# A change to a kernel

A Trainium2 kernel in raw Bass. Each change is traced through the code before it is run; then its result is given, and at the end why.

## The inputs

From the reference program:

~~~python
D_MODEL = 2048
BATCH = 1
SEQ = 256
DEPTH = 2
PLE_DIM = 256
EPS = 1e-6
RW_HEAD_DIM = 64
RW_WIDTH = D_MODEL // 4
RW_HEADS = RW_WIDTH // RW_HEAD_DIM
RW_DECAY_RANK = 32
RW_AAA_RANK = 32
RW_GATE_RANK = 96
RW_LN_EPS = 64e-5
RW_COLS = 3 * RW_WIDTH + RW_DECAY_RANK + RW_AAA_RANK + RW_GATE_RANK
GD_HEAD_DIM = 128
GD_WIDTH = 3 * D_MODEL // 8
GD_HEADS = GD_WIDTH // GD_HEAD_DIM
GD_CONV = 5
GD_CHUNK = 64
GD_COLS = 4 * GD_WIDTH + 4 * GD_HEADS
ML_V_DIM = 128
ML_QK_DIM = 64
ML_WIDTH = D_MODEL - RW_WIDTH - GD_WIDTH
ML_HEADS = ML_WIDTH // ML_V_DIM
ML_CHUNK = 64
ML_GATE_CAP = 15.0
ML_COLS = 2 * ML_HEADS * ML_QK_DIM + 2 * ML_WIDTH + 4 * ML_HEADS
N_IN = RW_COLS + GD_COLS + ML_COLS
D_FF = 11 * D_MODEL // 4
FFN_CONV = 3
kernel_name = "hybrid_rwkv7_gdn_mlstm_encoder"
~~~

The reference program's inputs, by name, type and shape:

~~~text
x: float32 [1, 256, 2048]
p: float32 [2, 1, 256, 256]
norm_mix: float32 [2, 2048]
w_in: float32 [2, 2048, 7120]
rw_shift_mu: float32 [2, 2, 1696]
rw_w0: float32 [2, 2, 512]
rw_w2: float32 [2, 2, 32, 512]
rw_a0: float32 [2, 2, 512]
rw_a2: float32 [2, 2, 32, 512]
rw_g2: float32 [2, 96, 512]
rw_k_k: float32 [2, 512]
rw_k_a: float32 [2, 512]
rw_r_k: float32 [2, 8, 64]
rw_ln_g: float32 [2, 512]
rw_ln_b: float32 [2, 512]
gd_conv_w: float32 [2, 5, 2304]
gd_a_log: float32 [2, 2, 6]
gd_dt_bias: float32 [2, 2, 6]
gd_norm_g: float32 [2, 128]
ml_i_bias: float32 [2, 2, 6]
ml_f_bias: float32 [2, 2, 6]
ml_norm_g: float32 [2, 768]
w_out: float32 [2, 2048, 2048]
norm_ffn: float32 [2, 2048]
w_up: float32 [2, 2048, 11264]
ffn_conv_w: float32 [2, 3, 11264]
ffn_conv_b: float32 [2, 11264]
w_down: float32 [2, 5632, 2048]
norm_ple: float32 [2, 2048]
w_ple_gate: float32 [2, 2048, 2048]
w_ple_proj: float32 [2, 256, 2048]
norm_final: float32 [2048]
~~~

## The kernel

This version passes the check below. Parts that the changes do not touch are left out, as marked.

~~~python
from contextlib import ExitStack
import math
import concourse.bass as bass
from concourse import mybir
from concourse.bass import ds
F32 = mybir.dt.float32
F32R = mybir.dt.float32r
BF16 = mybir.dt.bfloat16
I16 = mybir.dt.int16
ALU = mybir.AluOpType
ACT = mybir.ActivationFunctionType
AX_X = mybir.AxisListType.X
P = 128
# ... lines 14 to 17 left out
def trunk(nc, x, p, norm_mix, w_in, rw_shift_mu, rw_w0, rw_w2, rw_a0, rw_a2, rw_g2, rw_k_k, rw_k_a,
# ... lines 19 to 26 left out
    RC = RW // P
# ... lines 28 to 30 left out
    MH = ml_i_bias.shape[2]
    MW = MH * P
    GP, MP = GH // 2, MH // 2
# ... lines 34 to 37 left out
    assert NT == 2 and GP == MP and rw_a2.shape[2] == RD and 2 * RD <= 64 and GH % 2 == 0 and MH % 2 == 0
# ... lines 39 to 45 left out
    assert MT_C0 + MT_W == N_IN
# ... lines 47 to 68 left out
    assert SL % RING == 0 and all(s % RING == 0 for s in (SL_OUT, SL_UP, SL_DOWN, SL_PLE, 2 * KSLOTS))
# ... lines 70 to 76 left out
    with ExitStack() as ctx:
        def mono(ap, k=None):
            return ap.rearrange("p a c -> p (a c)")
# ... lines 80 to 109 left out
        LEVELS = 7
        lev = [sb(f"lev{d}", [P, LEVELS, P], BF16) for d in range(2)]
# ... lines 112 to 119 left out
        pin = mono(heads[:, PT:PT + NT * PLE // P, :]).rearrange("p (t c) -> p t c", t=NT)
# ... lines 121 to 136 left out
        TN = [sb(f"TN{d}", [P, 4, P]) for d in range(2)]
        TT = [sb(f"TT{d}", [P, 4, P]) for d in range(2)]
        XS = [sb(f"XS{d}", [P, 4, P]) for d in range(2)]
# ... lines 140 to 146 left out
        assert arena + 2 * g_bytes <= place - 8 * D + 4 * RW
# ... lines 148 to 158 left out
        zmt = zpart(NT * MT_W).rearrange("p (t c) -> p t c", t=NT)
        w2sb = YB[0:2 * RD, 0, RW:3 * RW].rearrange("p (d c) -> p d c", d=2)
        g2sb = YB[0:RG, 1, RW:2 * RW]
        ew = [YB[:, 1, RW + 3 * T * d:RW + 3 * T * (d + 1)].rearrange("p (k t) -> p k t", k=3) for d in range(2)]
        ch = YB[:, 0, RW:RW + 6 * T].rearrange("p (k t) -> p k t", k=6)
        chg = UA[:, 0:2, :]
        ewg = [UA[:, 2 + 2 * j:4 + 2 * j, :] for j in range(2)]
        mln = UA[:, 6:9, :].rearrange("p k t -> p (k t)")[:, 0:MW]
        V1 = UA[:, 9:12, :].rearrange("p k t -> p (k t)")[:, 0:NT * 2 * (P + 2)]\
            .rearrange("p (j h c) -> p j h c", j=NT, h=2)
        mrow = [cs[d][0:MH, 0:T] for d in range(2)]
        msq = mono(KB[1][:, :, :]).rearrange("p (k c) -> p k c", c=P)
        uf = [XS[d][:, 2:4, :] for d in range(2)]
        S0 = [XS[d][:, 0:2, :] for d in range(2)]
        ufg = [scores[d][:, 0, 2:4, :] for d in range(2)]
        S0g = [scores[d][:, 0, 0:2, :] for d in range(2)]
        pT = XS[0][:, :, :].rearrange("p a c -> p (a c)").rearrange("p (k t) -> p k t", t=T)
        ps = [ctx.enter_context(nc.psum_tensor(f"ps{i}", [P, 512], F32)) for i in range(8)]
        NAMES = """consts masks h_in rows_in mixp_in pin_in proj_in nf_in row_free mixp_free w2_in mln_in
# ... lines 178 to 184 stand in the diff
            gd_ss gd_rstd gd_done
            ml_x ml_tanh ml_f ml_ln ml_g ml_rt ml_rows ml_back ml_backc ml_expm ml_sig ml_in ml_sc ml_mb ml_arg ml_d
            ml_dm ml_p ml_num ml_numc ml_ss ml_rstd ml_done
            yt_psum yt_hi yt_ready up_gact up_gconv up_silu up_vact up_vconv up_done p_turned pt_ready ple_psum ple_sig
            fin_out out_done""".split()
        S = {n: sem(n) for n in NAMES}
        block = ctx.enter_context(nc.Block())
# ... lines 192 to 198 stand in the diff
            return ap.unsqueeze(1).to_broadcast([ap.shape[0], n, ap.shape[1]])
        w_in_v = w_in.rearrange("l (k p) n -> l p k n", p=P)
        w_out_v = w_out.rearrange("l (k p) n -> l p k n", p=P)
        w_up_v = w_up.rearrange("l (k p) n -> l p k n", p=P)
        w_down_v = w_down.rearrange("l (k p) n -> l p k n", p=P)
        w_pg_v = w_ple_gate.rearrange("l (k p) n -> l p k n", p=P)
        ROW_SRC = (("norm0", lambda L: norm_mix[L].rearrange("(c p) -> c p", p=P), KT),
                   ("norm1", lambda L: norm_ffn[L].rearrange("(c p) -> c p", p=P), KT),
                   ("norm2", lambda L: norm_ple[L].rearrange("(c p) -> c p", p=P), KT),
                   ("mu", lambda L: rw_shift_mu[L, 0, 0:3 * RW].rearrange("(c p) -> c p", p=P), 3 * RC),
                   ("mu1", lambda L: rw_shift_mu[L, 1, 0:3 * RW].rearrange("(c p) -> c p", p=P), 3 * RC),
                   ("w0", lambda L: rw_w0[L].rearrange("d (c p) -> (d c) p", p=P), 2 * RC),
                   ("a0", lambda L: rw_a0[L].rearrange("d (c p) -> (d c) p", p=P), 2 * RC),
                   ("k_k", lambda L: rw_k_k[L].rearrange("(c p) -> c p", p=P), RC),
                   ("k_a", lambda L: rw_k_a[L].rearrange("(c p) -> c p", p=P), RC),
                   ("r_k", lambda L: rw_r_k[L].rearrange("(c h) j -> c (h j)", h=2), RC),
                   ("conv", lambda L: gd_conv_w[L].rearrange("k (c p) -> (k c) p", p=P), TAPS * 3 * GH),
                   ("fconv", lambda L: ffn_conv_w[L].rearrange("k (c p) -> (k c) p", p=P), FTAPS * 2 * FT),
                   ("fbias", lambda L: ffn_conv_b[L].rearrange("(c p) -> c p", p=P), 2 * FT),
# ... lines 218 to 241 left out
        def third(ap, k):
            return ap.rearrange("p (k c) -> p k c", k=k)
# ... lines 244 to 300 left out
        def _(pool):
# ... lines 302 to 320 left out
            for m in range(LEVELS):
                b = 1 << m
                for d in range(2):
                    cols = lev[d][:, m, :].rearrange("p (n w) -> p n w", w=2 * b)
# ... lines 325 to 332 left out
                    sel(lev[d][:, m, :], lev[d][:, m, :], ALU.not_equal, 0, [[-1, P]], 1, 1.0)
# ... lines 334 to 336 left out
            with pool.Fori(0, DEPTH) as L:
                with pool.Fori(0, GP) as i:
                    n = pool.snap(L * (2 * GP) + i * 2)
                    for d in range(2):
                        pool.wait_ge(S["gd_d"], n + (d + 1))
                        pool.tensor_tensor(scores[d][:, 0, :, :], scores[d][:, 0, :, :], bmid(negstrict[d][:], 4),
                                           ALU.mult)
                        pool.tensor_tensor(scores[d][:, 1, :, :], scores[d][:, 1, :, :], bmid(incl[d][:], 4),
                                           ALU.mult).then_inc(S["gd_dm"], 1)
                    for d in range(2):
                        pool.wait_ge(S["ml_d"], n + (d + 1))
                        dg = ml_diag(d)
                        for h in range(2):
                            pool.tensor_tensor(dg[h], dg[h], bmid(incl[d][:], 2), ALU.mult)
# ... lines 351 to 360 left out
        def _(pe):
# ... lines 362 to 366 left out
            def mm(o_, a, b, start, stop):
                return pe.matmul(o_, a, b, start=start, stop=stop, skip_group_check=True)
            def turn(o_, a):
                n = a.shape[0]
                return pe.transpose(o_, a, ident[0:n, 0:n])
            def slot_wait(base, slot):
                pe.wait_ge(S["lo_ready"], base + (RING + slot + 1))
            def product(o_, a, b, first, last):
                mm(o_, a[0], b[0], first, False)
                mm(o_, a[0], b[1], False, False)
                return mm(o_, a[1], b[0], False, last)
            def wparts(slot, kk, lo, n):
                return tuple(w[:, slot % RING, kk, lo:lo + n] for w in (whi, wlo))
            def turn_rows(src, psum_sem):
                for g in range(4):
                    for t in range(NT):
                        if psum_sem == "ut_psum" and g % 2 == 0:
                            pe.wait_ge(S[f"u_ready{t}"], uq + (g // 2 + 1))
                        for c in range(4):
                            last = turn(ps[2 * g + t][:, c * P:(c + 1) * P], src[:, t, (4 * g + c) * P:(4 * g + c + 1) * P])
# ... lines 387 to 394 left out
                            at_slot(i, k)
                        slot_wait(base, slot)
                        for t in range(NT):
                            for kk in range(KS):
                                c = KS * k + kk
                                last = product(ps[bank_of(i, t)][:, :], (hi[:, c, t * P:(t + 1) * P], lo[:, c, t * P:(t + 1) * P]),
                                               wparts(slot, kk, 0, 512), c == 0, c == kt - 1)
                        last.then_inc(S["slot_done"], 1)
                    if after:
                        after(i)
            def rw_prepare(c, n, stage):
                if stage == 0:
                    pe.wait_ge(S["rw_sq"], n + 1)
                    mm(ps[7][:, 0:T], headones[:], ch[:, 2, :], True, True).then_inc(S["rw_ssq"], 1)
                    for t in range(NT):
                        last = turn(ps[3][:, t * P:(t + 1) * P], ch[:, 0, t * P:(t + 1) * P])
                    last.then_inc(S["rw_vt"], 1)
                if stage == 1:
                    pe.wait_ge(S["rw_cf"], n + 1)
# ... lines 414 to 449 stand in the diff
                pe.wait_ge(S["rows_in"], L * ROWS_TOTAL + ROWS_TOTAL)
                for j in range(PT):
                    last = turn(ps[j // 4][:, (j % 4) * P:(j % 4 + 1) * P], prow[:, j, :])
                last.then_inc(S["par_turned"], 1)
                pe.wait_ge(S["par_ready"], L + 1)
                uq = pe.snap(L * 6)
                turn_rows(YB, "ut_psum")
                nb = pe.snap(L * NB)
                for i, (kind, b, c0, tiles) in enumerate(blocks):
                    if i >= 2:
                        pe.wait_ge(S["blk_evac"], nb + (i - 1))
                    g = 4 * (i % 2)
                    for k in range(KSLOTS):
                        slot = SL_IN + KSLOTS * i + k
                        if i == 0 and k % 2 == 0:
                            pe.wait_ge(S["ut_ready"], L * 24 + max(4, k + 2))
                        slot_wait(base, slot)
                        for c in range(len(tiles or ())):
# ... lines 468 to 483 left out
                for j in range(2):
                    for c in range(RC):
                        for d in range(2):
                            last = mm(ps[4 * j + c][:, d * T:(d + 1) * T], w2sb[RD * j:RD * (j + 1), d, c * P:(c + 1) * P],
# ... lines 488 to 490 left out
                for t in range(NT):
                    last = mm(ps[t][:, :], zlora[0:RG, 1, t * P:(t + 1) * P], g2sb, True, True)
                last.then_inc(S["gate_psum"], 1)
                def gate_sums():
                    pe.wait_ge(S["gd_gl"], L + 1)
                    for d in range(2):
                        for t in range(NT):
                            mm(ps[7][:, 2 * GH * t + GH * d:2 * GH * t + GH * d + GH], incl[d][:],
                               gates[:, 0, t, GH * d:GH * d + GH], True, True)
                    for t in range(NT):
                        last = mm(ps[7][:, 64 + 2 * GH * t:64 + 2 * GH * (t + 1)], ones[:], gates[:, 0, t, :], True, True)
                    last.then_inc(S["gd_cum"], 1)
                def rw_pair(c, more):
                    n = pe.snap(L * RC + c)
                    n2 = pe.snap(n * 2)
                    m2 = pe.snap(L * (2 * (RC + GP)) + c * 2)
                    pe.wait_ge(S["rw_vtc"], n + 1)
                    pe.wait_ge(S["rw_coefc"], n + 1)
                    for d in range(2):
                        pe.wait_ge(S["rw_ops"], n2 + (d + 1))
                        for h in range(2):
                            for t in range(NT):
                                for j in range(2):
                                    hp = slice(64 * h, 64 * h + 64)
                                    last = mm(ps[4 * d + 2 * h + t][:, j * T:(j + 1) * T], KB[d][hp, j, t * P:(t + 1) * P],
                                              AR[d][hp, t, :, :], True, True)
                        last.then_inc(S["rw_sc"], 1)
                    for d in range(2):
                        F = FIRST[d]
                        pe.wait_ge(S["rw_masked"], n2 + (d + 1))
                        for h in range(2):
                            mm(ps[4 * d + 3][:, 64 * h:64 * h + 64], scores[d][:, 2 * h + F, 0, :],
                               Vt[:, F, 64 * h:64 * h + 64], True, True)
# ... lines 524 to 536 stand in the diff
                                      True, True)
                        last.then_inc(S["rw_u"], 1)
                    for d in range(2):
                        F = FIRST[d]
                        pe.wait_ge(S["rw_uf"], n2 + (d + 1))
                        mm(ps[4 * d + 1][:, 0:P], KBt[d][:, 0, :], Vt[:, F, :], True, False)
                        mm(ps[4 * d + 1][:, 0:P], KBt[d][:, 1, :], uf[d][:, 0, :], False, True).then_inc(S["rw_state"], 1)
                    for d in range(2):
                        B = 1 - FIRST[d]
                        pe.wait_ge(S["rw_s0"], n2 + (d + 1))
                        mm(ps[4 * d + 2][:, 0:P], AR[d][:, B, 0, :], S0[d][:, 0, :], True, False)
                        for h in range(2):
                            last = mm(ps[4 * d + 2][:, 64 * h:64 * h + 64], scores[d][:, 2 * h + B, 0, :],
                                      Vt[:, B, 64 * h:64 * h + 64], False, h == 1)
                        last.then_inc(S["rw_pv2"], 1)
                    for d in range(2):
                        B = 1 - FIRST[d]
                        pe.wait_ge(S["rw_rf2"], n2 + (d + 1))
                        for h in range(2):
                            last = mm(ps[4 * d][:, P + 64 * h:P + 64 * h + 64], TT[d][:, 2 * h + B, :],
# ... lines 557 to 563 left out
                    for d in range(2):
                        F, B = FIRST[d], 1 - FIRST[d]
                        pe.wait_ge(S["rw_uf2"], n2 + (d + 1))
                        y = ps[4 * d + 3]
                        mm(y[:, B * P:(B + 1) * P], AR[d][:, B, 1, :], S0[d][:, 0, :], True, False)
                        for t, u in ((B, 1), (F, 0)):
                            for h in range(2):
                                o_ = y[:, t * P + 64 * h:t * P + 64 * h + 64]
                                mm(o_, scores[d][:, 2 * h + t, 1, :], Vt[:, t, 64 * h:64 * h + 64], False, False)
                                last = mm(o_, scores[d][:, 2 * h + t, 3, :], uf[d][:, u, 64 * h:64 * h + 64], False, True)
# ... lines 574 to 581 left out
                for j in range(2):
                    for d in range(2):
                        for t in range(NT):
                            last = turn(ps[j][0:MH, d * T + t * P:d * T + (t + 1) * P],
# ... lines 586 to 588 left out
                for j, rowt in enumerate((TN[0], TT[0])):
                    rr = mono(rowt[0:MH, :, :], 4)
                    for d in range(2):
                        for t in range(NT):
                            q = (4 * j + 2 * d + t) * MH
                            last = mm(ps[2][:, q:q + MH], rr[:, d * T + t * P:d * T + (t + 1) * P], ident[0:MH, 0:MH], True, True)
                last.then_inc(S["ml_back"], 1)
                mh = slice(0, MH)
                def ml_pair(n, n2, stage):
                    if stage == 1:
                        pe.wait_ge(S["ml_in"], n + 1)
                        for d in range(2):
                            for h in range(2):
                                last = mm(ps[4 * d + 3][:, h * T:(h + 1) * T], small[mh, 8 + h:9 + h].to_broadcast([MH, P]),
                                          mrow[d], True, True)
                            last.then_inc(S["ml_mb"], 1)
                    if stage == 2:
                        pe.wait_ge(S["ml_arg"], n2 + 2)
                        for h in range(2):
                            hp = slice(64 * h, 64 * h + 64)
                            for j in range(NT):
                                last = mm(ps[4 * h + 3][:, j * T:(j + 1) * T], KB[0][hp, 1, j * P:(j + 1) * P],
                                          KB[0][hp, 0, :], True, True)
                        last.then_inc(S["ml_sc"], 1)
                    if stage in (4, 5):
# ... lines 614 to 618 left out
                        for h in range(2):
                            for t in range(NT):
                                js = [j for j in range(NT) if (j <= t if d == 0 else j >= t)]
                                for j in js:
                                    last = mm(ps[4 * h + 3][:, t * (P + 1):(t + 1) * (P + 1)],
# ... lines 624 to 626 left out
                with pe.Fori(0, GP) as i:
                    n = pe.snap(L * GP + i)
                    n2 = pe.snap(n * 2)
                    m2 = pe.snap(L * (2 * (RC + GP)) + (i * 2 + 2 * RC))
                    pe.wait_ge(S["gd_sq"], n + 1)
                    for j in range(2):
                        last = mm(ps[j][:, :], ones[:], mono(KB[j][:, :, :], 2), True, True)
                    last.then_inc(S["gd_ssq"], 1)
                    for h in range(2):
                        for t in range(NT):
                            last = turn(ps[2][:, (2 * h + t) * P:(2 * h + t + 1) * P], chg[:, h, t * P:(t + 1) * P])
                    last.then_inc(S["gd_vt"], 1)
                    pe.wait_ge(S["gd_qk"], n + 1)
                    for h in range(2):
                        for t in range(NT):
                            last = turn(ps[3][:, (2 * h + t) * P:(2 * h + t + 1) * P], AR[h][:, t, 0, :])
                    last.then_inc(S["gd_kt"], 1)
                    for h in range(2):
                        for t in range(NT):
                            last = mm(ps[6 + h][:, t * T:(t + 1) * T], AR[h][:, t, 0, :], AR[h][:, t, :, :], True, True)
                    last.then_inc(S["gd_sc"], 1)
                    for d in range(2):
                        for h in range(2):
                            for t in range(NT):
                                o_ = slice((2 * h + t) * P, (2 * h + t + 1) * P)
                                lg = gs[:, 0 + 2 * t + d, h:h + 1].to_broadcast([P, P])
                                lb = gs[:, 4 + 2 * t + d, h:h + 1].to_broadcast([P, P])
                                mm(ps[4 * d + 1][:, o_], lg, incl[d][:], True, True)
# ... lines 655 to 669 stand in the diff
                        last.then_inc(S["gd_u"], 1)
                    pe.wait_ge(S["ml_numc"], n2 + 2)
                    for d in range(2):
                        F = FIRST[d]
                        pe.wait_ge(S["gd_uf"], n2 + (d + 1))
                        for h in range(2):
                            last = mm(ps[4 * d + 1][:, h * P:(h + 1) * P], XS[d][:, h, :], ufg[d][:, h, :], True, True)
                        last.then_inc(S["gd_state"], 1)
                        for h in range(2):
                            j = 2 * h + F
                            mm(ps[4 * d + 3][:, j * P:(j + 1) * P], scores[d][:, 3, j, :], ufg[d][:, h, :], True, True)
                    for d in range(2):
                        B = 1 - FIRST[d]
                        pe.wait_ge(S["gd_s0"], n2 + (d + 1))
                        for j in range(2):
                            for h in range(2):
                                last = mm(ps[4 * d + 2][:, (2 * j + h) * P:(2 * j + h + 1) * P], AR[h][:, B, j, :],
                                          S0g[d][:, h, :], True, True)
                        last.then_inc(S["gd_ks"], 1)
                    for d in range(2):
                        B = 1 - FIRST[d]
                        pe.wait_ge(S["gd_rs"], n2 + (d + 1))
                        for h in range(2):
                            last = mm(ps[4 * d][:, (2 + h) * P:(3 + h) * P], TT[d][:, 2 * h + B, :], rf[d][:, h, :], True, True)
                        last.then_inc(S["gd_us"], 1)
                    for d in range(2):
                        B = 1 - FIRST[d]
                        pe.wait_ge(S["gd_usc"], n2 + (d + 1))
                        for h in range(2):
                            j = 2 * h + B
                            last = mm(ps[4 * d + 3][:, j * P:(j + 1) * P], scores[d][:, 3, j, :], KBt[d][:, h, :], True, True)
# ... lines 701 to 731 left out
                for k in range(PLE // P):
                    for t in range(NT):
                        last = turn(ps[7][:, (2 * k + t) * P:(2 * k + t + 1) * P], pin[:, t, k * P:(k + 1) * P])
# ... lines 735 to 739 left out
                def after(i):
                    if i == 0:
                        pe.wait_ge(S["proj_in"], L * 16 + 16)
                    for t in range(NT):
                        for k in range(PLE // P):
                            last = mm(ps[4 * (i % 2) + 2 + t][:, :], pT[:, k, t * P:(t + 1) * P],
# ... lines 746 to 749 left out
        def _(act):
            act.wait_ge(S["consts"], 1)
            def a(o_, i_, f, **kw):
                return act.activation(o_, i_, f, **kw)
# ... lines 754 to 761 left out
            def rms(q):
                for t in range(NT):
                    act.drain()
                    a(small[:, 12:12 + NO], ssum[:, NO * t:NO * (t + 1)], ACT.Copy, accum_out=small[:, t:t + 1])
# ... lines 766 to 768 left out
            def normalise(q):
                act.wait_ge(S["rstd_ready"], q)
                for h in range(2):
                    cols = slice(h * D // 2, (h + 1) * D // 2)
                    a(YB[:, 1, cols], H[:, 1, cols], ACT.Copy, scale=small[:, 5:6]).then_inc(S["u_ready1"], 1)
            def rsqrt(o_, i_, scale, bias):
                a(o_, i_, ACT.Ln, scale=scale, bias=bias)
                act.drain()
                return a(o_, o_, ACT.Exp, scale=-0.5)
            def rw_prepare(n, n2, stage):
                if stage == 0:
                    act.wait_ge(S["rw_ssq"], n + 1)
                    rsqrt(ch[:, 3, :], ps[7][:, 0:T], 1.0, epsb[:, 0:1]).then_inc(S["rw_rn"], 1)
                    act.wait_ge(S["rw_vt"], n + 1)
                    a(mono(Vt[:, 2:4, :], 2), ps[3][:, 0:T], ACT.Copy).then_inc(S["rw_vtc"], 1)
                if stage in (1, 2):
                    d = stage - 1
                    act.wait_ge(S["rw_cs"], n2 + stage)
                    a(ew[d][:, 0, :], cs[d][:, :], ACT.Exp, scale=-KAPPA)
                    a(ew[d][:, 1, :], cs[d][:, :], ACT.Exp, scale=KAPPA)
# ... lines 789 to 806 stand in the diff
                for slot in range(first, min(end, SL)):
                    w = slot_width(slot)
                    act.wait_ge(S[f"landed{slot % RING}"], landed + 16 * (slot // RING + 1))
                    act.wait_ge(S["slot_done"], base + (slot + 1))
                    a(whi[:, slot % RING, :, 0:w], ring[:, slot % RING, :, 0:w], ACT.Copy).then_inc(S["hi_ready"], 1)
            def turned_hi(psum_sem, hi_sem, q8, row=None):
                for g in range(4):
                    for t in range(NT):
                        act.wait_ge(S[psum_sem], q8 + (2 * g + t + 1))
                        bank = third(ps[2 * g + t][:, :], 4)
                        if row is None:
                            last = a(uhi[:, 4 * g:4 * g + 4, t * P:(t + 1) * P], bank, ACT.Copy)
                        for c in range(4 if row is not None else 0):
                            k = 4 * g + c
                            last = a(uhi[:, k, t * P:(t + 1) * P], bank[:, c, :], ACT.Copy, scale=par[:, row + k:row + k + 1])
                        last.then_inc(S[hi_sem], 1)
            for i in range(NO - 1):
                squares(0, i, mono(XS[1][:, :, :]))
            with act.Fori(0, DEPTH) as L:
# ... lines 826 to 828 left out
                squares(act.snap(L * (3 * NO)), NO - 1, mono(XS[1][:, :, :]))
# ... lines 830 to 851 left out
                for i, (kind, b, c0, tiles) in enumerate(blocks):
# ... lines 853 to 856 left out
                    if kind not in ("rw", "lora", "gdq"):
                        continue
                    act.wait_ge(S["slot_done"], sl + (RING + end))
                    for c, w in enumerate(tiles):
                        if kind == "rw":
                            sc, dst = mu_mid[:, RC * b + c:RC * b + c + 1], zrw[:, RC * b + c, :]
                        elif kind == "lora":
# ... lines 864 to 867 left out
                        last = a(dst, ps[4 * (i % 2) + c][0:w, 0:T], ACT.Copy, scale=sc)
# ... lines 869 to 878 left out
                for t in range(NT):
                    last = a(sgate[:, t, :], ps[t][:, :], ACT.Copy)
                last.then_inc(S["gate_ready"], 1)
                activated(NB - 1)
                def gate_factors(lv):
                    if lv == 1:
# ... lines 885 to 891 left out
                    if lv == 3:
# ... lines 893 to 897 left out
                    if lv == 5:
# ... lines 899 to 902 left out
                def rw_pair(c, more):
                    n = act.snap(L * RC + c)
                    n2 = act.snap(n * 2)
                    m2 = act.snap(L * (2 * (RC + GP)) + c * 2)
                    t1(m2, (lambda lv: rw_prepare(n + 1, n2 + 2, lv - 2)) if more else gate_factors)
                    for src, dst, k, done in (("rw_u", uf, 0, "rw_uf"), ("rw_pv2", rf, 1, "rw_rf2"), ("rw_u2", uf, 1, "rw_uf2")):
                        for d in range(2):
                            bank = {"rw_u": ps[4 * d][:, 0:P], "rw_pv2": ps[4 * d + 2][:, 0:P], "rw_u2": ps[4 * d][:, P:2 * P]}[src]
                            act.wait_ge(S[src], n2 + (d + 1))
                            a(dst[d][:, k, :], bank, ACT.Copy).then_inc(S[done], 1)
# ... lines 913 to 921 left out
                def ml_pair(n2, lv):
                    if lv == 2:
# ... lines 924 to 926 left out
                with act.Fori(0, GP) as i:
                    n = act.snap(L * GP + i)
                    n2 = act.snap(n * 2)
                    m2 = act.snap(L * (2 * (RC + GP)) + (i * 2 + 2 * RC))
                    act.wait_ge(S["gd_ssq"], n + 1)
                    for j in range(2):
                        a(mono(ewg[j], 2), ps[j][:, :], ACT.Ln, bias=epsb[:, 0:1])
# ... lines 934 to 938 left out
                    a(mono(Vt, 4), ps[2][:, :], ACT.Copy).then_inc(S["gd_vtc"], 1)
                    act.wait_ge(S["gd_kt"], n + 1)
                    a(mono(OT, 4), ps[3][:, :], ACT.Copy).then_inc(S["gd_ktc"], 1)
# ... lines 942 to 944 left out
                    t1(m2, lambda lv: ml_pair(n2, lv))
                    for src, dst, lo, done in (("gd_u", ufg, 0, "gd_uf"), ("gd_us", KBt, T, "gd_usc")):
# ... lines 947 to 949 left out
                        for d in range(2):
                            act.wait_ge(S[src], n2 + (d + 1))
                            a(mono(dst[d][:, :, :], 2), ps[4 * d][:, lo:lo + T], ACT.Copy).then_inc(S[done], 1)
# ... lines 953 to 955 left out
                for i in range(NO):
                    split_hi(sl, la, SL_OUT + KSLOTS * i + AHEAD, SL_OUT + KSLOTS * (i + 1) + AHEAD)
                    squares(act.snap(L * (3 * NO) + NO), i, mono(XS[1][:, :, :]))
# ... lines 959 to 986 left out
                for i in range(NO):
                    end = SL_PLE + KSLOTS * (i + 1)
                    split_hi(sl, la, end - KSLOTS + AHEAD, end + AHEAD)
                    if i:
                        squares(act.snap(L * (3 * NO) + 3 * NO), i - 1, mono(XS[1][:, :, :]))
                    act.wait_ge(S["slot_done"], sl + (RING + end))
                    for t in range(NT):
                        last = a(mono(TN[t][:, :, :], 4), ps[4 * (i % 2) + t][:, :], ACT.Sigmoid)
                    last.then_inc(S["ple_sig"], 1)
            squares(3 * NO * DEPTH, NO - 1, mono(XS[1][:, :, :]))
            rms(3 * DEPTH + 1)
        @block.vector
        def _(v):
# ... lines 1000 to 1004 left out
            def norm(q):
# ... lines 1006 to 1008 left out
                for h in range(2):
                    cols = slice(h * D // 2, (h + 1) * D // 2)
# ... lines 1011 to 1017 left out
            def turned_lo(hi_sem, ready_sem, q8, row=None):
                for g in range(4):
                    for t in range(NT):
                        v.wait_ge(S[hi_sem], q8 + (2 * g + t + 1))
                        bank = third(ps[2 * g + t][:, :], 4)
# ... lines 1023 to 1030 left out
            def add_taps(groups):
                for k in range(len(groups[0][2])):
                    for psum, z, taps in groups:
                        off, w = taps[k]
                        lo, hi = max(0, -off), T - max(0, off)
                        last = v.scalar_tensor_tensor(z[:, lo:hi], psum[:, lo + off:hi + off], w, z[:, lo:hi], MUL, ADD)
                    if k < len(groups[0][2]) - 1:
                        v.drain()
                return last
            def residual(slot0, kt, sl):
                for i in range(NO):
                    end = slot0 + kt // KS * (i + 1)
                    split_lo(sl, end - kt // KS + AHEAD, end + AHEAD)
                    v.wait_ge(S["slot_done"], sl + (RING + end))
                    for t in range(NT):
                        hh = H[:, t, 512 * i:512 * i + 512]
                        last = v.tensor_tensor(hh, hh, ps[2 * i + t][:, :], ADD)
                    last.then_inc(S["h_chunk"], 1)
# ... lines 1049 to 1064 stand in the diff
                v.drain()
                v.tensor_tensor(sq, OL, OL, MUL)
                v.drain()
                v.tensor_reduce(st[:, 1, :], sq, AX_X, ADD).then_inc(S[fam + "_ss"], 1)
            def head_out(i, n, fam, gain, gate, col):
                v.wait_ge(S[fam + "_rstd"], n + 1)
                v.tensor_tensor(OL, OL, bc(st[:, 2, :], P), MUL)
                v.drain()
                for h in range(2):
                    v.tensor_tensor(OL[:, 2 * h:2 * h + 2, :], OL[:, 2 * h:2 * h + 2, :], gain(h), MUL)
                v.drain()
                o4 = OL.rearrange("p (h t) c -> p h t c", h=2)
                for t in range(NT):
                    last = v.tensor_tensor(YB[:, t, ds(i * T + col, T)].rearrange("p (h c) -> p h c", h=2), o4[:, :, t, :],
                                           gate(t), MUL)
                last.then_inc(S[fam + "_done"], 1)
            with v.Fori(0, DEPTH) as L:
                sl = v.snap(L * SL)
# ... lines 1083 to 1096 left out
                for i, (kind, b, c0, tiles) in enumerate(blocks):
# ... lines 1098 to 1100 left out
                    if kind in ("rw", "lora", "gdq"):
# ... lines 1102 to 1104 left out
                        for c, w in enumerate(tiles):
# ... lines 1106 to 1108 left out
                            elif kind == "rw":
# ... lines 1110 to 1131 left out
                for d in range(2):
                    v.tensor_copy(scores[d][:, :, 2, :], bmid(ident[:, :], 4))
                v.drain()
                def rw_prepare(c, n, stage):
# ... lines 1136 to 1143 left out
                    if stage in (1, 2):
# ... lines 1145 to 1160 left out
                        F = FIRST[d]
                        e = F * P + LAST_COL[d]
                        v.tensor_tensor(mid[d][:, 2:3], cs[d][:, e:e + 1], mid[d][:, 1 - F:2 - F], ADD)
# ... lines 1164 to 1179 left out
                    if stage == 5:
                        for d in range(2):
                            v.wait_ge(S["rw_exp"], n * 2 + (d + 1))
                            v.tensor_tensor(KB[d][:, :, :], KB[d][:, :, :], bmid(ew[d][:, 1, :], 2), MUL)
# ... lines 1184 to 1186 left out
                def rw_operands(c, n):
                    v.wait_ge(S["rw_vtc"], n + 1)
                    v.tensor_copy(Vt[:, 0:2, :], Vt[:, 2:4, :])
                    for d in range(2):
                        v.tensor_copy(mid[d][:, 4:5], mid[d][:, 3:4])
                        v.scalar_tensor_tensor(AR[d][:, :, 0, :], third(ch[:, 4, :], 2), -1.0, third(ew[d][:, 2, :], 2), MUL, MUL)
                        v.tensor_tensor(AR[d][:, :, 1, :], third(zrw[:, c, :], 2), third(ew[d][:, 0, :], 2), MUL)\
# ... lines 1194 to 1196 left out
                def gate_logs(lv):
                    if lv == 0:
                        v.tensor_tensor(gx[:, 0, :, 0:NG], zgt[:, :, GW:GW + NG], bmid(gpar[:, 0, :], NT), ADD)
                        v.tensor_scalar(gx[:, 0, :, NG:2 * NG], zgt[:, :, GW + NG:GW + 2 * NG], -1.0, None, MUL)
                        for j in range(2):
                            last = v.tensor_tensor(gy[:, 0, :, NM * j:NM * (j + 1)],
                                                   zmt[:, :, 2 * MW + NM * j:2 * MW + NM * (j + 1)], bmid(gpar[:, 2 + j, :], NT), ADD)
# ... lines 1204 to 1206 left out
                    if lv == 2:
# ... lines 1208 to 1210 left out
                        v.scalar_tensor_tensor(gates[:, 0, :, :], gx[:, 2, :, 0:NG], -1.0, bmid(gpar[:, 1, :], NT), MUL, MUL)
# ... lines 1212 to 1217 left out
                    if lv == 4:
# ... lines 1219 to 1227 left out
                def rw_pair(c, more):
                    n = v.snap(L * RC + c)
                    n2 = v.snap(n * 2)
                    m2 = v.snap(L * (2 * (RC + GP)) + c * 2)
                    v4 = mono(Vt[:, 0:2, :], 2).rearrange("p (g c) -> p g c", c=64)
                    b4 = mono(OL[:, 2:4, :], 2).rearrange("p (g c) -> p g c", c=64)
                    v.tensor_tensor(b4, v4, bc(coef[:, :, :].rearrange("p t h -> p (t h)"), 64), MUL)
                    for d in range(2):
# ... lines 1236 to 1241 left out
                        invert_start(d, scores[d][:, :, 2, :])
                    for d in range(2):
                        v.wait_ge(S["rw_pv"], n2 + (d + 1))
                        v.tensor_copy(rf[d][:, 0, :], ps[4 * d + 3][:, 0:P])
                        v.tensor_copy(mono(KBt[d][:, :, :], 2), ps[4 * d + 3][:, T:2 * T]).then_inc(S["rw_rf"], 1)
                    invert(m2, (lambda lv: rw_prepare(c + 1, n + 1, lv)) if more else gate_logs)
# ... lines 1248 to 1253 left out
                    o2 = mono(OL[:, 0:2, :], 2)
# ... lines 1255 to 1263 left out
                    t4 = mono(OT[:, 0:2, :], 2).rearrange("p (g c) -> p g c", c=64)
                    q4 = mono(OT[:, 2:4, :], 2).rearrange("p (g c) -> p g c", c=64)
# ... lines 1266 to 1278 left out
                    v.tensor_tensor(tt, tt, bmid(lnp[:, 0, ds(c * P, P)], 2), MUL)
                    v.drain()
                    v.tensor_tensor(tt, tt, bmid(lnp[:, 1, ds(c * P, P)], 2), ADD)
# ... lines 1282 to 1298 left out
                lf_r, F_r, e_r, M_r, m_r = (mono(b_[0:MH, :, :], 4) for b_ in (XS[0], XS[1], TN[0], TN[1], TT[0]))
# ... lines 1300 to 1360 left out
                with v.Fori(0, GP) as i:
# ... lines 1362 to 1368 left out
                    m2 = v.snap(L * (2 * (RC + GP)) + (i * 2 + 2 * RC))
# ... lines 1370 to 1375 left out
                    for h in range(2):
                        kh, qh = zgd[:, i * 2 + (GH + h), :], zgd[:, i * 2 + h, :]
                        v.tensor_tensor(AR[h][:, :, 0, :], third(kh, 2), third(ewg[1][:, h, :], 2), MUL)
                        last = v.scalar_tensor_tensor(AR[h][:, :, 1, :], third(qh, 2), P ** -0.5, third(ewg[0][:, h, :], 2), MUL, MUL)
# ... lines 1380 to 1390 left out
                    for d in range(2):
# ... lines 1392 to 1398 left out
                        v.tensor_tensor(scores[d][:, 2, :, :], scores[d][:, 2, :, :], bmid(ident[:, :], 4), ADD)\
                            .then_inc(S["gd_nt"], 1)
                        invert_start(d, scores[d][:, 2, :, :])
                    invert(m2, lambda lv: ml_pair(i, n, n2, lv))
                    v.wait_ge(S["gd_vtc"], n + 1)
                    v.wait_ge(S["gd_ktc"], n + 1)
                    for d in range(2):
                        F = FIRST[d]
                        v.wait_ge(S["inv_t"], m2 * LEV + (2 * LEV - 1 + d))
                        for h in range(2):
                            for t in range(NT):
                                v.tensor_scalar(TN[d][:, 2 * h + t, :], Vt[:, 2 * h + t, :], gs[:, 20 + 2 * t + d, h:h + 1], None, MUL)
                            v.tensor_scalar(XS[d][:, h, :], OT[:, 2 * h + F, :], gs[:, 16 + 2 * F + d, h:h + 1], None, MUL)
# ... lines 1412 to 1415 left out
                    head_squares("ml", msq)
                    for d in range(2):
                        v.wait_ge(S["gd_state"], n2 + (d + 1))
                        v.tensor_copy(mono(S0g[d], 2), ps[4 * d + 1][:, 0:T]).then_inc(S["gd_s0"], 1)
                    for d in range(2):
                        B = 1 - FIRST[d]
                        v.wait_ge(S["gd_ks"], n2 + (d + 1))
                        for h in range(2):
                            v.scalar_tensor_tensor(rf[d][:, h, :], ps[4 * d + 2][:, h * P:(h + 1) * P], gs[:, 4 + 2 * B + d, h:h + 1],
                                                   TN[d][:, 2 * h + B, :], MUL, ADD)
                            last = v.tensor_scalar(XS[d][:, 2 + h, :], ps[4 * d + 2][:, (2 + h) * P:(3 + h) * P],
                                                   gs[:, 12 + 2 * B + d, h:h + 1], None, MUL)
                        last.then_inc(S["gd_rs"], 1)
                    head_out(i, n, "ml", lambda h: bmid(mln[:, ds(i * T + h * P, P)], 2),
# ... lines 1430 to 1432 left out
                    for d in range(2):
                        v.wait_ge(S["gd_y"], n2 + (d + 1))
                        if d == 0:
                            v.tensor_copy(mono(OL, 4), ps[3][:, :])
                        else:
                            v.tensor_tensor(mono(OL, 4), mono(OL, 4), ps[7][:, :], ADD)
                        v.drain()
                        ob = o4[:, :, 1 - FIRST[d], :]
                        v.tensor_tensor(ob, ob, XS[d][:, 2:4, :], ADD)
                        v.drain()
                    head_squares("gd", OT)
                    head_out(i, n, "gd", lambda h: bmid(gdn[:, :], 2),
# ... lines 1445 to 1472 left out
                for i in range(NO):
# ... lines 1474 to 1477 left out
                    for t in range(NT):
                        s_ = mono(TN[t][:, :, :], 4)
                        v.tensor_tensor(s_, s_, ps[4 * (i % 2) + 2 + t][:, :], MUL)
                    v.drain()
                    for t in range(NT):
                        hh = H[:, t, 512 * i:512 * i + 512]
                        last = v.tensor_tensor(hh, hh, mono(TN[t][:, :, :], 4), ADD)
# ... lines 1485 to 1512 left out
~~~

## The check

Each version is built for the chip and then run in the instruction-level simulator with its race detector on. The run must end, and the outputs must be finite and agree with the reference within bounds. A version can fail by a data race, a semaphore race, a deadlock, NaN or inf, wrong values, a read of memory that it has not written, or a refusal by the build. The simulator fills memory that was never written with NaN and refuses most reads of bytes that still belong to an earlier tile.

## Change 1, to the kernel above

~~~diff
--- before.py
+++ after.py
@@ -178,7 +178,7 @@
             landed0 landed1 landed2 landed3 hi_ready lo_ready slot_done par_turned par_ready h_ready h_chunk rms_ready rstd_ready u_ready0 u_ready1 ut_psum ut_hi ut_ready
             blk_scaled blk_evac lora_act lora_psum lora_ready gate_psum gate_ready
             rw_sq rw_ssq rw_rn rw_vt rw_vtc rw_cs rw_exp rw_cf rw_coef rw_coefc rw_ops rw_sc rw_masked rw_pv rw_rf
-            inv_t1 inv_t1p inv_tn1 inv_x inv_xs inv_t inv_tn inv_tt0 inv_tt1
+            inv_tn1 inv_x inv_xs inv_q inv_t inv_tn inv_tq inv_tt0 inv_tt1 inv_th
             rw_u rw_uf rw_state rw_s0 rw_pv2 rw_rf2 rw_u2 rw_uf2 rw_y rw_yc rw_var rw_rstd rw_done
             gd_sp gd_ln gd_gl gd_cum gd_cumc gd_exp gd_silu gd_sq gd_ssq gd_rn gd_vt gd_vtc gd_qk gd_kt gd_ktc gd_sc
             gd_gb gd_arg gd_d gd_dm gd_nt gd_rhs gd_u gd_uf gd_state gd_s0 gd_ks gd_rs gd_us gd_usc gd_y gd_yc
@@ -192,7 +192,10 @@
         FIRST = (0, NT - 1)
         LAST_COL = (P - 1, 0)
         LEV = LEVELS - 1
-        assert LEV % 2 == 0
+        SMALL = 4
+        assert LEV == SMALL + 2 and 1 << (SMALL + 1) == 32
+        EARLY = (slice(0, P // 2), slice(P // 2, P))
+        LATE = EARLY[::-1]
         def bc(ap, n):
             return ap.unsqueeze(2).to_broadcast([ap.shape[0], ap.shape[1], n])
         def bmid(ap, n):
@@ -414,36 +417,49 @@
                     for t in range(NT):
                         last = mm(ps[7][:, 2 * t:2 * t + 2], ch[:, 3, t * P:(t + 1) * P], headones[:, 0:P:64], True, True)
                     last.then_inc(S["rw_coef"], 1)
-            def invert_start(m2, d):
-                pe.wait_ge(S["inv_t1"], m2 + (d + 1))
-                for j in range(4):
-                    last = turn(ps[4 * d + 1][:, j * P:(j + 1) * P], TT[d][:, j, :])
-                last.then_inc(S["inv_t1p"], 1)
             def invert(m2, nt, between=None):
                 ml = pe.snap(m2 * LEV)
-                mh = pe.snap(m2 * (LEV // 2))
-                mn = pe.snap(m2 * (LEV - 1))
+                ms = pe.snap(m2 * SMALL)
+                mt = (pe.snap(m2 * (SMALL // 2)), pe.snap(m2 * (LEV // 2)))
                 for lv in range(LEV):
                     for d in range(2):
+                        E, F = EARLY[d], LATE[d]
                         if lv == 0:
                             pe.wait_ge(S["inv_tn1"], m2 + (d + 1))
+                        elif lv <= SMALL:
+                            pe.wait_ge(S["inv_tn"], ms + (2 * lv - 1 + d))
                         else:
-                            pe.wait_ge(S["inv_tn"], mn + (2 * lv - 1 + d))
+                            pe.wait_ge(S["inv_tq"], m2 + (d + 1))
                         for j in range(4):
-                            last = mm(ps[4 * d][:, j * P:(j + 1) * P], nt(d, j), TN[d][:, j, :], True, True)
+                            if lv < LEV - 1:
+                                last = mm(ps[4 * d][:, j * P:(j + 1) * P], nt(d, j), TN[d][:, j, :], True, True)
+                            else:
+                                last = mm(ps[4 * d][:, 64 * j:64 * j + 64], nt(d, j)[E, :], TN[d][E, j, E], True, True)
                         last.then_inc(S["inv_x"], 1)
                     for d in range(2):
+                        E, F = EARLY[d], LATE[d]
                         pe.wait_ge(S["inv_xs"], ml + (2 * lv + d + 1))
-                        if lv:
-                            pe.wait_ge(S[f"inv_tt{d}"], mh + lv)
-                        if lv < LEV - 1:
+                        if lv == LEV - 1 and d == 0:
+                            pe.wait_ge(S["inv_th"], m2 + 1)
+                        elif lv:
+                            pe.wait_ge(S[f"inv_tt{d}"], mt[d] + lv)
+                        if lv == LEV - 2:
                             for j in range(4):
-                                mm(ps[4 * d + 1][:, j * P:(j + 1) * P], TT[d][:, j, :], XS[d][:, j, :], True, True)
+                                last = mm(ps[4 * d + 1][E, 64 * j:64 * j + 64], TT[d][:, j, E], XS[d][:, j, E], True, True)
+                            last.then_inc(S["inv_q"], 1)
                         for j in range(4):
-                            last = mm(ps[4 * d + 2][:, j * P:(j + 1) * P], XS[d][:, j, :], TT[d][:, j, :], True, True)
+                            if lv < LEV - 1:
+                                last = mm(ps[4 * d + 2][:, j * P:(j + 1) * P], XS[d][:, j, :], TT[d][:, j, :], True, True)
+                            else:
+                                last = mm(ps[4 * d + 2][:, 64 * j:64 * j + 64], XS[d][F, j, :], TT[d][F, j, F], True, True)
                         last.then_inc(S["inv_t"], 1)
                     if between and lv in between:
                         between[lv]()
+            def inverted(m2, d):
+                if d:
+                    pe.wait_ge(S["inv_tt1"], m2 * (LEV // 2) + LEV)
+                else:
+                    pe.wait_ge(S["inv_th"], m2 + 2)
             with pe.Fori(0, DEPTH) as L:
                 base = pe.snap(L * SL)
                 pe.wait_ge(S["h_ready"], L * 3 + 1)
@@ -524,13 +540,12 @@
                         for j in range(2):
                             last = turn(ps[4 * d + 3][:, T + j * P:T + (j + 1) * P], KB[d][:, j, F * P:(F + 1) * P])
                         last.then_inc(S["rw_pv"], 1)
-                        invert_start(m2, d)
                     invert(m2, lambda d, j: scores[d][:, j, 2, :],
                            {1: lambda: rw_prepare(c + 1, n + 1, 0), 5: lambda: rw_prepare(c + 1, n + 1, 1)} if more
                            else {3: gate_sums})
                     for d in range(2):
                         F = FIRST[d]
-                        pe.wait_ge(S[f"inv_tt{d}"], m2 * (LEV // 2) + LEV)
+                        inverted(m2, d)
                         pe.wait_ge(S["rw_rf"], n2 + (d + 1))
                         for h in range(2):
                             last = mm(ps[4 * d][:, 64 * h:64 * h + 64], TT[d][:, 2 * h + F, :], rf[d][:, 0, 64 * h:64 * h + 64],
@@ -655,15 +670,13 @@
                                 mm(ps[4 * d][:, o_], lg, incl[d][:], True, False)
                                 last = mm(ps[4 * d][:, o_], lb, ident[:], False, True)
                         last.then_inc(S["gd_gb"], 1)
-                    for d in range(2):
-                        invert_start(m2, d)
                     pe.wait_ge(S["gd_nt"], n2 + 2)
                     pe.wait_ge(S["gd_vtc"], n + 1)
                     pe.wait_ge(S["gd_ktc"], n + 1)
                     invert(m2, lambda d, j: scores[d][:, 2, j, :], {lv: lambda lv=lv: ml_pair(n, n2, lv) for lv in (1, 2, 4, 5)})
                     for d in range(2):
                         F = FIRST[d]
-                        pe.wait_ge(S[f"inv_tt{d}"], m2 * (LEV // 2) + LEV)
+                        inverted(m2, d)
                         pe.wait_ge(S["gd_rhs"], n2 + (d + 1))
                         for h in range(2):
                             last = mm(ps[4 * d][:, h * P:(h + 1) * P], TT[d][:, 2 * h + F, :], TN[d][:, 2 * h + F, :], True, True)
@@ -789,18 +802,26 @@
                     a(ew[d][:, 2, :], ew[d][:, 2, :], ACT.Exp, scale=-KAPPA)
                     a(mid[d][:, 3:4], mid[d][:, 2:3], ACT.Exp, scale=-KAPPA).then_inc(S["rw_exp"], 1)
             def t1(m2, between=None):
-                for d in range(2):
-                    act.wait_ge(S["inv_t1p"], m2 + (d + 1))
-                    a(mono(TN[d][:, :, :], 4), ps[4 * d + 1][:, :], ACT.Copy).then_inc(S["inv_tn1"], 1)
                 ml = act.snap(m2 * LEV)
+                ms = act.snap(m2 * SMALL)
                 for lv in range(LEV):
-                    for d in range(2):
+                    if lv == LEV - 2:
+                        for d in range(2):
+                            act.wait_ge(S["inv_q"], m2 + (d + 1))
+                            a(TN[d][EARLY[d], :, EARLY[d]], ps[4 * d + 1][EARLY[d], 0:2 * P].rearrange("p (j c) -> p j c", j=4), ACT.Copy)\
+                                .then_inc(S["inv_tq"], 1)
+                    for d in range(2):
+                        if lv >= SMALL and d == 0:
+                            continue
+                        if lv < SMALL:
+                            act.wait_ge(S["inv_tn"], ms + (2 * lv + d + 1))
+                        else:
+                            act.wait_ge(S["inv_t"], ml + (2 * lv + d + 1))
                         if lv < LEV - 1:
-                            act.wait_ge(S["inv_t"], ml + (2 * lv + d + 1))
-                            a(mono(TN[d][:, :, :], 4), ps[4 * d + 1][:, :], ACT.Copy).then_inc(S["inv_tn"], 1)
-                    if lv == LEV - 1:
-                        act.wait_ge(S["inv_t"], ml + (2 * lv + 2))
-                    a(mono(TT[1][:, :, :], 4), ps[6][:, :], ACT.Copy).then_inc(S["inv_tt1"], 1)
+                            a(mono(TT[d][:, :, :], 4), ps[4 * d + 2][:, :], ACT.Copy).then_inc(S[f"inv_tt{d}"], 1)
+                        else:
+                            a(TT[d][EARLY[d], :, LATE[d]], ps[4 * d + 2][EARLY[d], 0:2 * P].rearrange("p (j c) -> p j c", j=4), ACT.Copy)\
+                                .then_inc(S[f"inv_tt{d}"], 1)
                     if between:
                         between(lv)
             def split_hi(base, landed, first, end):
@@ -1049,16 +1070,31 @@
                 v.drain().then_inc(S["h_ready"], 1)
             def invert_start(d, nt):
                 v.drain()
-                v.tensor_tensor(TT[d][:, :, :], nt, bmid(lev[1 - d][:, 0, :], 4), MUL).then_inc(S["inv_t1"], 1)
+                v.tensor_tensor(TT[d][:, :, :], nt, bmid(lev[1 - d][:, 0, :], 4), MUL)
+                v.drain()
+                v.transpose(mono(TN[d][:, :, :], 4), mono(TT[d][:, :, :], 4)).then_inc(S["inv_tn1"], 1)
             def invert(m2, between=None):
                 ml = v.snap(m2 * LEV)
                 for lv in range(LEV):
                     for d in range(2):
                         v.wait_ge(S["inv_x"], ml + (2 * lv + d + 1))
-                        v.tensor_tensor(XS[d][:, :, :], third(ps[4 * d][:, :], 4), bmid(lev[d][:, lv + 1, :], 4), MUL)\
-                            .then_inc(S["inv_xs"], 1)
-                    v.wait_ge(S["inv_t"], ml + (2 * lv + 1))
-                    v.tensor_copy(mono(TT[0][:, :, :], 4), ps[2][:, :]).then_inc(S["inv_tt0"], 1)
+                        if lv < LEV - 1:
+                            v.tensor_tensor(XS[d][:, :, :], third(ps[4 * d][:, :], 4), bmid(lev[d][:, lv + 1, :], 4), MUL)\
+                                .then_inc(S["inv_xs"], 1)
+                        else:
+                            v.tensor_copy(XS[d][LATE[d], :, EARLY[d]], ps[4 * d][LATE[d], 0:2 * P].rearrange("p (j c) -> p j c", j=4))\
+                                .then_inc(S["inv_xs"], 1)
+                    for d in range(2):
+                        if lv >= SMALL and d:
+                            continue
+                        v.wait_ge(S["inv_t"], ml + (2 * lv + d + 1))
+                        if lv < SMALL:
+                            v.transpose(mono(TN[d][:, :, :], 4), ps[4 * d + 2][:, :]).then_inc(S["inv_tn"], 1)
+                        elif lv == SMALL:
+                            v.tensor_copy(mono(TT[0][:, :, :], 4), ps[2][:, :]).then_inc(S["inv_th"], 1)
+                        else:
+                            v.tensor_copy(TT[0][EARLY[0], :, LATE[0]], ps[2][EARLY[0], 0:2 * P].rearrange("p (j c) -> p j c", j=4))\
+                                .then_inc(S["inv_th"], 1)
                     if between:
                         between(lv)
             def head_squares(fam, sq):
~~~

### Trace

1. Diff in order.
- Names: `inv_t1`, `inv_t1p` go; `inv_q`, `inv_tq`, `inv_th` come.
- Constants: `SMALL = 4`, `EARLY`/`LATE` are the two 64-halves, swapped for d=1.
- PE: `invert_start` (four transposes into `ps[4d+1]`) goes; `invert` gets new waits, a half-size product into `ps[4d+1]` at lv 4, and half-size products in `ps[4d]` and `ps[4d+2]` at lv 5; `inverted` is new.
- PE callers in `rw_pair` and the gd loop use `inverted`.
- ACT `t1`: copies TT for both directions at lv 0..3, d=1 only at lv 4 and 5, and TN quarters at lv 4.
- Vector: `invert_start` transposes TT into TN; `invert` transposes `ps[4d+2]` into TN at lv 0..3 and copies TT[0] at lv 4 and 5.

2. Semaphore totals per pair, where m2 advances by 2.
`inv_tn`: vector, 2 each at lv 0..3, so 8 = m2*SMALL step. PE at lv waits `ms + 2*lv-1+d`: lv 1 gives 1, 2; lv 4 gives 7, 8. These match the preceding level's transposes.
`inv_tt0`: ACT, lv 0..3, 4 per pair; `mt[0]` steps by 2*2=4.
`inv_tt1`: ACT, lv 0..5, 6 per pair; `mt[1]` steps by 6.
`inv_th`: vector, lv 4 and 5, 2 per pair.
`inv_q` and `inv_tq`: 2 each. `inv_x`, `inv_xs`, `inv_t`: 12 each = m2*LEV step.
For the second pair (m2=2), the bases are 8, 4, 6, 2, 12. Each semaphore has one incrementing engine.

3. Does a DVE transpose equal a full transpose here? The Trainium skill's VectorE page says only 32×32 blocks are transposed. TT after `invert_start` is masked to 2×2 blocks; lv 0, 1, 2, 3 grow them to 4, 8, 16, 32. Every nonzero lies in a diagonal 32-block, so block transposition gives TN exactly, zeros elsewhere included. At lv 4 blocks become 64, and there the code stops transposing. The assertion `1 << (SMALL + 1) == 32` agrees.

4. Lv 4 mathematics. TN after the level is TT^T·XS. The code computes `TT[d][:, j, E]` against `XS[d][:, j, E]`, giving rows E and columns E, all 128 contraction rows. ACT places `ps[4d+1][E, 0:256]` into `TN[E,:,E]`, same partitions both sides. Meanwhile TT itself is updated in full from `ps[4d+2]`.

5. Lv 5 mathematics. X[F,E] = A[F,E]·TN[E,E], since TN[F,E] is still zero. The product contracts over `nt[E,:]` and `TN[E,j,E]`, 4×64 = 256 columns; only rows F are copied to `XS[F,:,E]`. The mask keeps the merging block and the diagonal, so omission loses nothing if direction d has later rows F. `FIRST = (0, NT-1)` and `LAST_COL = (P-1, 0)` put d=0 forward, agreeing.
Then TT[E,F] = X[F,E]^T·TT[F,F]: the code uses `XS[F,j,:]` and `TT[F,j,F]`. The F columns of XS hold finite lv-4 values, and the resulting F rows are not read. Diagonal quarters of TT stay valid from lv 4, and TT[F,E] stays zero.

6. Do ACT and vector meet in `ps[4d+2]`? At lv 0..3 vector reads it after `inv_t`, and ACT waits `inv_tn >= ms + 2*lv+d+1`, which is that vector read's completion. So the two reads are sequential. PE overwrites the bank at lv+1 only after `inv_tt{d} >= mt[d]+lv`, the ACT read. At lv 4 and 5, bank 2 belongs to vector and bank 6 to ACT; PE's lv-5 overwrite waits `inv_th m2+1` and `inv_tt1 +5`. No bank overlap remains.

7. Banks `ps[4d]` and `ps[4d+1]`. PE rewrites `ps[4d]` at lv+1 after `inv_tn` (or `inv_tq`), each downstream of the vector's `inv_xs` read. `ps[4d+1]` is written at lv 4; its earlier score contents precede vector's `invert_start`, behind `inv_tn1`. The printed hooks between levels use banks 3 and 7. ACT's read finishes before PE passes `inv_tq` at lv 5, hence before `rw_state` or `gd_state` writes the bank.

8. SBUF hazards. TN rewritten by a transpose at lv: PE's read in the X product precedes `inv_t`, and the PE page states matmuls complete in program order. ACT's TT write: PE's read precedes `inv_t`, which `inv_tn` follows. ACT's TN write at lv 4 follows `inv_q`, after the X read. XS at lv 5 is written after `inv_x`, after all lv-4 reads. At lv 0 PE reads TT without an `inv_tt` wait, but `inv_tn1` comes from a later vector instruction that follows a drain.
In `invert_start`, does the transpose read a stale TT? `v.drain()` stands between.

9. TN is now written by vector earlier than ACT used to write it. In the gd loop the previous TN holds rhs: PE read it at `gd_u`, before `gd_uf`, `gd_state` and the vector's wait on the latter. The PLE use of TN is read by vector itself. The gd loop's lines before `invert_start` are left out, so any other scratch use is not settled there.

10. After the inversion: `inverted` for d=0 waits `inv_th m2+2`, the last write of TT[0]; d=1 waits six `inv_tt1`. The vector's rhs writes into TN and XS wait `inv_t` 11+d, past PE's reads. The `rw_u` write to `ps[4d]` is past `inv_xs`.

11. Can the hooks deadlock? ACT lv 4 waits `inv_q`, needing `inv_tn` and `inv_tt` of lv 3, issued before ACT's lv-3 hook. Vector lv 5 waits `inv_x`, needing `inv_tq` from ACT after hook 3. Visible ACT hook 3 work waits on vector stages 1 (`rw_cs`), issued earlier. No visible cycle.

12. Legality. DVE reads PSUM fp32 and writes SBUF, 128×512, both multiples of 32. PE outputs start at partition 64 with M=64, and operands at 64 with K=64: multiples of 32 that the TensorE page allows. Different row tiles land in different banks. The default dtype of `sb` is left out; the removed `turn(ps..., TT)` into fp32 PSUM suggests fp32.

13. Forecast: no fault is met in the printed lines. The riskiest new access is ACT and vector both reading `ps[4d+2]`, closed by ACT's wait on `inv_tn`. The residue is the build's view of the transpose and of half-tile operands.

Verdict before the run: it passes the check (chance of passing: 82 in 100).

### Result

The version passed the check. It also gave the right result on a Trainium2 chip.

## Why change 1 passed

A near version failed with a data race:

~~~text
PsumBankConflict: PSUM bank conflict (core 0): Activation READ(ps2) and the earlier DVE READ(ps2) both use PSUM bank 2, partitions 0-31, and nothing orders them: the earlier instruction is DVE instruction #371 and engine Activation is only synchronized with DVE instructions through #369.
Prior Instruction I-13461 : DVE StreamTranspose wait:S[inv_t]>=R[DVE_tmp_13452] out=[dt.float32@TN0_92_set:[[512, 128], [1, 512]]] in=[dt.float32@ps2_set:[[512, 128], [1, 512]]]  update:S[inv_tn]++1
[cut]
~~~

From that version to this one:

~~~diff
--- before.py
+++ after.py
@@ -435,5 +435,5 @@
                                 last = mm(ps[4 * d][:, j * P:(j + 1) * P], nt(d, j), TN[d][:, j, :], True, True)
                             else:
-                                last = mm(ps[4 * d][F, 64 * j:64 * j + 64], nt(d, j)[E, F], TN[d][E, j, E], True, True)
+                                last = mm(ps[4 * d][:, 64 * j:64 * j + 64], nt(d, j)[E, :], TN[d][E, j, E], True, True)
                         last.then_inc(S["inv_x"], 1)
                     for d in range(2):
@@ -446,5 +446,5 @@
                         if lv == LEV - 2:
                             for j in range(4):
-                                last = mm(ps[4 * d + 1][E, 64 * j:64 * j + 64], TT[d][E, j, E], XS[d][E, j, E], True, True)
+                                last = mm(ps[4 * d + 1][E, 64 * j:64 * j + 64], TT[d][:, j, E], XS[d][:, j, E], True, True)
                             last.then_inc(S["inv_q"], 1)
                         for j in range(4):
@@ -452,5 +452,5 @@
                                 last = mm(ps[4 * d + 2][:, j * P:(j + 1) * P], XS[d][:, j, :], TT[d][:, j, :], True, True)
                             else:
-                                last = mm(ps[4 * d + 2][E, 64 * j:64 * j + 64], XS[d][F, j, E], TT[d][F, j, F], True, True)
+                                last = mm(ps[4 * d + 2][:, 64 * j:64 * j + 64], XS[d][F, j, :], TT[d][F, j, F], True, True)
                         last.then_inc(S["inv_t"], 1)
                     if between and lv in between:
@@ -804,4 +804,5 @@
             def t1(m2, between=None):
                 ml = act.snap(m2 * LEV)
+                ms = act.snap(m2 * SMALL)
                 for lv in range(LEV):
                     if lv == LEV - 2:
@@ -813,5 +814,8 @@
                         if lv >= SMALL and d == 0:
                             continue
-                        act.wait_ge(S["inv_t"], ml + (2 * lv + d + 1))
+                        if lv < SMALL:
+                            act.wait_ge(S["inv_tn"], ms + (2 * lv + d + 1))
+                        else:
+                            act.wait_ge(S["inv_t"], ml + (2 * lv + d + 1))
                         if lv < LEV - 1:
                             a(mono(TT[d][:, :, :], 4), ps[4 * d + 2][:, :], ACT.Copy).then_inc(S[f"inv_tt{d}"], 1)
~~~

The weak point is PSUM bank `ps[4 * d + 2]` at levels 0 to 3. Vector transposes it into TN, ACT copies it into TT, and both become ready on the same PE increment of `inv_t`. The line that orders them is `act.wait_ge(S["inv_tn"], ms + (2 * lv + d + 1))`: that value is reached only when the transpose of that level and direction has completed.

The near version had ACT wait on `inv_t` there. Its message names that pair: the DVE StreamTranspose, waiting on `inv_t`, and an Activation read of `ps2`. ACT was synchronized through DVE instruction #369, and the transpose was #371. Hunks 4 and 5 add `ms` and the `inv_tn` wait; the wider operands in the other hunks do not touch this ordering.

The rule stands in the message and in the Trainium skill's PSUM page: two engines on one bank and quadrant collide, two reads included. At levels 4 and 5 ACT skips d=0 and Vector skips d=1, so `inv_t` suffices. The skill page measures an error and mostly wrong data for such overlaps; the near version on a chip: not run.

The trace in hindsight. The forecast was right. Step 6 decided it, finding the two readers and the `inv_tn` wait between them.

One index in step 6 is false: "PE overwrites the bank at lv+1 only after `inv_tt{d} >= mt[d]+lv`". At level lv+1 the wait is `mt[d]` + lv + 1, counting the ACT copy of level lv. The step's own lv-5 value, +5, is right.

The totals in step 2 recount: 8, 4, 6, 2 and 12 per pair.

Step 5 (mask contents), step 9 (earlier scratch use of TN), step 11 (hidden hooks) and step 12 (the dtype of `sb`) rested partly on left-out lines. The pass settles these for the simulator and the build; the chip result was also right.

To carry over. When a change gives one PSUM bank a second reader on another engine, check that one reader waits, directly or through another engine's waits, for the other's completion, since a shared wait on the producer leaves the two reads unordered.
